# A change to a kernel

A Trainium2 kernel in raw Bass. Each change is traced through the code before it is run; then its result is given, and at the end why.

## The inputs

From the reference program:

~~~python
D_MODEL = 1024
BATCH = 1
SEQ = 1024
DEPTH = 1
D_MIX = D_MODEL
D_POOL = D_MIX // 4
POOL_WINDOWS = (2, 4, 8, 16)
N_POOL_GROUPS = len(POOL_WINDOWS)
POOL_GROUP = D_POOL // N_POOL_GROUPS
D_RWKV = D_MIX - D_POOL
HEAD_SIZE = 64
N_RWKV_HEADS = D_RWKV // HEAD_SIZE
D_DECAY_LORA = 64
D_AAA_LORA = 64
D_GATE_LORA = 128
D_RWKV_IN = 3 * D_RWKV + D_DECAY_LORA + D_AAA_LORA + D_GATE_LORA
D_IN = D_POOL + D_RWKV_IN
N_GROUPS = 4
EXPERTS_PER_GROUP = 8
N_EXPERTS = N_GROUPS * EXPERTS_PER_GROUP
TOP_K = 2
D_EXPERT = D_MODEL // 4
ROW_BLOCK = 128
LN_EPS = 1e-5
LNX_EPS = 64e-5
DEEPNORM_ALPHA = (2.0 * DEPTH) ** 0.25
DEEPNORM_BETA = (8.0 * DEPTH) ** -0.25
DEPTH_2 = 2
CTX_LEN = 256
GRID_W = 64
Q_BLOCK = 128
ROPE_THETA = 10000.0
NORM_EPS = 1e-6
N_MIXERS = 2
GQA_HEADS = 16
GQA_KV_HEADS = 4
GQA_GROUP = GQA_HEADS // GQA_KV_HEADS
GQA_HEAD_DIM = 64
GQA_WIDTH = GQA_HEADS * GQA_HEAD_DIM
GQA_KV_WIDTH = GQA_KV_HEADS * GQA_HEAD_DIM
GQA_CTX_COLS = 2 * GQA_KV_WIDTH
def setup_inputs(seed=0):
    out = dict(first_inputs(seed))
    for name, value in second_inputs(seed + 1).items():
        if name != "x":
            out[name + "_2"] = value
    return out
def setup_inputs(seed=0):
    import zlib
    import numpy as np
    out = dict(_drawn_inputs(seed))
    spreads = {}
    factors = {'w_up': 3.086,
     'a0': 4.536,
     'k_k': 4.469,
     'k_a': 3.454,
     'lnx_b': 8.0,
     'ln1_b': 3.837,
     'router_group_b': 7.924,
     'router_expert_b': 8.0,
     'ln2_b': 5.457,
     'ctx_2': 8.0,
     'c_ctx_2': 3.705,
     'l0_b_mod_2': 8.0,
     'l0_norm_2': 8.0,
     'l0_q_norm_2': 8.0,
     'l0_k_norm_2': 8.0,
     'l1_b_mod_2': 8.0,
     'l1_norm_2': 8.0,
     'l1_kv_a_norm_2': 8.0,
     'l1_q_a_norm_2': 8.0,
     'l1_w_q_b_2': 4.369,
     'l1_q_norm_2': 8.0,
     'l1_k_nope_norm_2': 8.0,
     'l1_k_rope_norm_2': 8.0}
    for name, (base, spread) in spreads.items():
        noise = np.random.default_rng([zlib.crc32(name.encode()), seed]).standard_normal(out[name].shape)
        drawn = base * np.exp(spread * noise) if base else spread * noise
        out[name] = __import__('jax').numpy.asarray(drawn.astype(out[name].dtype))
    for name, factor in factors.items():
        out[name] = (out[name] * factor).astype(out[name].dtype)
    return out
~~~

## The kernel

This version passes the check below. Parts that the changes do not touch are left out, as marked.

~~~python
import itertools
import math
from contextlib import ExitStack
import numpy as np
import concourse.bass as bass
from concourse import mybir
F32 = mybir.dt.float32
I32 = mybir.dt.int32
U32 = mybir.dt.uint32
ALU = mybir.AluOpType
ACT = mybir.ActivationFunctionType
AX = mybir.AxisListType.X
P = 128
S = 1024
D = 1024
NT = S // P
ALPHA = 2.0 ** 0.25
CDEC = math.exp(-0.5)
# ... lines 19 to 56 left out
def rope_tables():
    out = []
    for rot in (64, 32):
        rows = S // 64
        row = np.repeat(np.arange(rows, dtype=np.float32), 64)
        col = np.tile(np.arange(64, dtype=np.float32), rows)
# ... lines 63 to 71 left out
        out.append(np.concatenate([np.cos(ang), sn], axis=-1).astype(np.float32))
    return np.ascontiguousarray(np.concatenate(out, axis=-1))
# ... lines 74 to 86 left out
    def wait_ge(self, sem, value):
        if value > 0 and self.known.get(id(sem), 0) < value:
            self.known[id(sem)] = value
            self.e.wait_ge(sem, value)
# ... lines 91 to 95 left out
        self.sb = ctx.enter_context(nc.sbuf_tensor("sb", [P, SBN], F32))
# ... lines 97 to 122 left out
def weave(a, b):
    a, b, out, seen = list(a), list(b), [], set()
    while a or b:
        if a:
# ... lines 127 to 129 left out
            else:
                out.append(st)
        if b:
# ... lines 133 to 135 left out
            else:
                out.append(b.pop(0))
# ... lines 138 to 142 left out
def mixers(k, a, dr, c_tok):
# ... lines 144 to 185 left out
    at = k.f(at_o, 16 * 384).rearrange("p (u s t) -> p u s t", u=16, s=3)
# ... lines 187 to 190 left out
    G = [k.f(sm_o + 256, 128), k.f(sm_o + 384, 128)]
# ... lines 192 to 202 left out
    dve_out, act_out, pool_out = k.flags("dve_out", "act_out", "pool_out")
# ... lines 204 to 211 left out
    t = dict(raw=FREE, poolout=FREE, mix=FREE, prep_end=[FREE], scan_end=FREE, groups_end=FREE, fin=FREE, yfree=FREE,
             bv=FREE, sam=FREE, ym=FREE, Gu=FREE, G=FREE)
# ... lines 214 to 221 left out
    rows = [("mu_shift", 0, 20), ("w0", 20, 6), ("a0", 26, 6), ("k_k", 32, 6), ("k_a", 38, 6),
            ("r_k", 44, 6), ("lnx_g", 50, 6), ("lnx_b", 56, 6), ("pool_scale", 62, 2)]
    for name, r0, n in rows:
# ... lines 225 to 277 left out
    def pe_program(kind, *x):
# ... lines 279 to 386 left out
        elif kind == "scan_r":
# ... lines 388 to 391 left out
            for n in ("zr", "tok0", "tok1", "G"):
                pe.wait_ge(*t[n])
            if c:
                pe.e.matmul(R[:, 0:128], zr[:, c, 0, :], G[c % 2], start=True, stop=False, skip_group_check=True)
# ... lines 396 to 410 left out
        elif kind == "scan_y":
# ... lines 412 to 420 left out
            if c:
                pe.e.matmul(Y, G[c % 2], zr[:, c, 1, :], start=True, stop=False, skip_group_check=True)
# ... lines 423 to 431 left out
        elif kind == "fin_mean":
# ... lines 433 to 436 left out
            t["mean", half] = summed.at
# ... lines 438 to 553 left out
    def dve_program(kind, *x):
# ... lines 555 to 733 left out
        elif kind == "scan_y":
            f, c = x
            if c < 7:
                g1, gsx = G[(c + 1) % 2], Gs[c % 2]
# ... lines 738 to 750 left out
                free[4] = t["G"] = t["Gu"] = scan_v.at
            t["ymp"] = t["ym"]
        elif kind == "fin_mean":
            f, half = x
            dve.wait_ge(*t["mean", half])
# ... lines 756 to 798 left out
    def pool_ahead(kind, *x):
# ... lines 800 to 807 left out
        elif kind == "scan_r":
            f, c = x
            if 0 < c < 7:
                pool.wait_ge(*t["G"])
                pool.wait_ge(*t["fc"])
                pool.e.tensor_scalar(Gs[c % 2], G[c % 2], fc[:, 16 + c:17 + c], None, ALU.mult).then_inc(*scan_p.up())
# ... lines 814 to 861 left out
        cc_in, act_out = k.flags("cc_in", "act_out")
# ... lines 863 to 906 left out
def out_and_norm(k, a, dr, c_tok):
# ... lines 908 to 933 left out
    product, turned, dve_out, pool_out, evac_a, evac_v = k.flags("product", "turned", "dve_out", "pool_out", "evac_a", "evac_v")
# ... lines 935 to 951 left out
    t["rows"] = row_in.at
# ... lines 953 to 961 left out
    def pe_program(kind, *x):
# ... lines 963 to 983 left out
        elif kind == "route":
            n = x[0]
            pe.wait_ge(*t["hTready"])
            pe.wait_ge(*t["rows"])
# ... lines 988 to 992 left out
    def act_program(kind, *x):
# ... lines 994 to 1000 left out
        elif kind == "modulation":
            made.append(Modulation(k, a, dr))
    def dve_program(kind, *x):
# ... lines 1004 to 1016 left out
        elif kind == "scale":
# ... lines 1018 to 1021 left out
            dve.wait_ge(*t["rows"])
# ... lines 1023 to 1045 left out
def experts(k, a, dr, c_tok, mod):
# ... lines 1047 to 1075 left out
    sp.e.dma_start(dr["rows"].rearrange("(p b) o -> p (b o)", p=P), zero[:, 0:NBLK]).then_inc(*rows_io.up(16))
# ... lines 1077 to 1195 left out
    def pool_scatter(t_dst):
# ... lines 1197 to 1199 left out
        for c in range(16):
            pool.e.indirect_dma_start(
                out=dr["rows"], out_offset=bass.IndirectOffsetOnAxis(ap=desti[:, c:c + 1].bitcast(U32), axis=0),
# ... lines 1203 to 1233 left out
    sp.e.dma_start(rw[0:NBLK, :], dr["rows"].rearrange("(b p) o -> b (p o)", p=P)).then_inc(*rows_io.up(16))
# ... lines 1235 to 1281 left out
    for b in range(NBLK + 1):
        if b < NBLK:
            order.append(("gate", b))
        if b:
            order.append(("hid", b - 1))
        if b < NBLK:
            if b + 1 < NBLK:
                order.append(("turn", b + 1))
            order.append(("up", b))
        if b:
            order.append(("down", b - 1))
# ... lines 1293 to 1302 left out
        elif kind in ("gate", "up"):
# ... lines 1304 to 1460 left out
CTX = 2
NTT = CTX + NT
# ... lines 1463 to 1491 left out
class Feed:
    def __init__(self, k, srcs, xbuf, junk, small, hTs, columns, banks):
# ... lines 1494 to 1499 left out
        self.slot, self.t, self.place = {}, {}, {}
        self.x_in = k.flags("x_in0", "x_in1")
        self.squared, self.mean, self.root, self.divided, self.turned, self.out_v, self.out_a = k.flags(
            "f_squared", "f_mean", "f_root", "f_divided", "f_turned", "f_out_v", "f_out_a")
    def sp_load(self, key):
        s = self.slot[key] = self.loads % 2
# ... lines 1506 to 1509 left out
    def act_square(self, key):
        act, s = self.k.act, self.slot[key]
        act.wait_ge(*self.t["x", key])
        act.wait_ge(*self.junk_free)
        act.wait_ge(*self.squared.at)
        act.e.activation(self.junk, self.x[s], ACT.Square, accum_out=self.small[s]).then_inc(*self.squared.up())
        self.t["sq", key] = self.squared.at
    def dve_mean(self, key):
        s = self.slot[key]
        self.k.dve.wait_ge(*self.t["sq", key])
        dve_inv_rms(self.k, self.small[s], self.small[s], 1.0 / D, self.mean)
        self.t["mean", key] = self.mean.at
    def pool_root(self, key):
        self.k.pool.wait_ge(*self.t["mean", key])
        pool_root(self.k, self.small[self.slot[key]], self.root)
        self.t["root", key] = self.root.at
    def dve_divide(self, key):
        s = self.slot[key]
# ... lines 1528 to 1530 left out
    def pe_turn(self, key, h):
        k, s = self.k, self.slot[key]
        if h == 0:
            self.place[key] = self.turns % len(self.hTs)
# ... lines 1535 to 1542 left out
    def dve_turn(self, key, side):
        k, b, col, p = self.k, self.banks[0], self.columns.cols[side], self.place[key]
# ... lines 1545 to 1551 left out
    def act_turn(self, key, side):
        k, b, col, p = self.k, self.banks[-1], self.columns.cols[side], self.place[key]
# ... lines 1554 to 1567 left out
class Pairs:
# ... lines 1569 to 1596 left out
    def act_exp(self, g, b):
# ... lines 1598 to 1602 left out
        self.t["exp", g, b] = self.expd.at
# ... lines 1604 to 1607 left out
    def pe_turn(self, g, u):
        k, nk = self.k, self.pairs[g][2]
        k.pe.wait_ge(*self.free6)
        for j, x in enumerate(self.part(g, u)):
            b, c = x // nk, x % nk
            k.pe.wait_ge(*self.t["exp", g, b])
# ... lines 1614 to 1640 left out
def gqa(k, a, dr, c_tok):
# ... lines 1642 to 1658 left out
    V = new(2560).rearrange("p (c f) -> p c f", c=NTT)
# ... lines 1660 to 1682 left out
    feed = Feed(k, srcs, xb, jk, small, [hT, ogT], columns, (4, 5))
    kv_in, q_in, g_in, o_in, gates_in, row_in = k.flags("wo_in0", "wo_in1", "wo_in2", "wo_in3", "wo_in4", "par_in")
    res_in, out_st = k.flag("ew_in0"), k.flag("ew_in1")
    product, turned, normed, evac_v, evac_a, rooted, squared = k.flags(
# ... lines 1687 to 1697 left out
    order = [("load", 0), ("load", 1), ("columns",), ("weights",), ("square", 0), ("mean", 0), ("divide", 0), ("turn", 0),
             ("load", 2), ("square", 1), ("mean", 1), ("divide", 1)]
    for i in range(NTT):
        if i + 1 < NTT:
            order += [("turn", i + 1)]
        if i + 3 < NTT:
            order += [("load", i + 3)]
        if i + 2 < NTT:
            order += [("square", i + 2), ("mean", i + 2), ("divide", i + 2)]
# ... lines 1707 to 1712 left out
    order += [("kturn", NTT - 1)]
    def pe_keys(kind, i=None):
# ... lines 1715 to 1717 left out
        elif kind == "kv":
            p = feed.place[i]
# ... lines 1720 to 1734 left out
    def act_keys(kind, i=None):
        if kind == "columns":
            columns.act_load()
        elif kind == "square":
# ... lines 1739 to 1741 left out
        elif kind == "ksquare":
# ... lines 1743 to 1745 left out
            act.e.activation(heads4(tmp[:, 0:256]), heads4(k.bank(i % 2)[:, 0:256]), ACT.Square).then_inc(*squared.up())
            t["ksq"] = squared.at
# ... lines 1748 to 1751 left out
    def dve_keys(kind, i=None):
        if kind == "columns":
            columns.dve_scale()
        elif kind == "mean":
            feed.dve_mean(i)
        elif kind == "divide":
            feed.dve_divide(i)
        elif kind == "turn":
            feed.dve_turn(i, side(i))
        elif kind == "ksquare":
            dve.wait_ge(*t["ksq"])
            dve.e.tensor_reduce(ss[:, 0:4], heads4(tmp[:, 0:256]), AX, ALU.add).then_inc(*normed.up())
            dve.wait_ge(*normed.at)
            dve_inv_rms(k, rs[:, 0:4], ss[:, 0:4], 1.0 / 64, normed)
            t["kmean"] = normed.at
        elif kind == "kscale":
            dve.wait_ge(*t["kroot"])
            dve.wait_ge(*row_in.at)
            dve.wait_ge(*t["kfree", i % 2])
            dve.e.tensor_tensor(heads4(kb(i)), heads4(k.bank(i % 2)[:, 0:256]), bc(rs[:, 0:4], 2, 64), ALU.mult).then_inc(*normed.up())
            t["ksrc"] = normed.at
            dve.wait_ge(*normed.at)
            dve.e.tensor_tensor(heads4(kb(i)), heads4(kb(i)), bc(kn, 1, 4), ALU.mult).then_inc(*normed.up())
            t["k", i] = normed.at
        elif kind == "kadd":
            dve.wait_ge(*t["krot"])
            dve.e.tensor_tensor(heads4(kb(i)), heads4(kb(i)), bc(rope[:, i - CTX, 0:64], 1, 4), ALU.mult).then_inc(*normed.up())
            dve.wait_ge(*normed.at)
            dve.e.tensor_tensor(heads4(kb(i)), heads4(kb(i)), heads4(tmp[:, 256:512]), ALU.add).then_inc(*normed.up())
            t["k", i] = normed.at
        elif kind == "kturn":
            dve.wait_ge(*t["kturn"])
            dve.e.tensor_copy(kT[:, :, P * i:P * i + P], k.bank(6)[:, 0:256].rearrange("p (a t) -> p a t", a=2)).then_inc(*evac_v.up())
            t["kT"] = free[6] = evac_v.at
    def pool_keys(kind, i=None):
        if kind == "mean":
            feed.pool_root(i)
        elif kind == "ksquare":
            pool.wait_ge(*t["kmean"])
            pool_root(k, rs[:, 0:4], rooted)
            t["kroot"] = rooted.at
        elif kind == "kcos":
            pool.wait_ge(*t["k", i])
            pool_rotate(k, heads4(kb(i)), heads4(tmp[:, 256:512]), rope[:, i - CTX, 64:128], 4, 64, rotated)
            t["krot"] = rotated.at
    def sp_keys(kind, i=None):
        if kind == "load":
            feed.sp_load(i)
        elif kind == "weights":
            sp.wait_ge(*columns.loaded)
            sp.e.dma_start(wkv, wv[:, :, 0:512]).then_inc(*kv_in.up(16))
            for s in range(2):
                sp.e.dma_start(gates[s], dr["mod"][0, s, 2 * D:3 * D].partition_broadcast(P)).then_inc(*gates_in.up(16))
            sp.e.dma_start(qn, a["l0_q_norm_2"].partition_broadcast(P)).then_inc(*row_in.up(16))
            sp.e.dma_start(kn, a["l0_k_norm_2"].partition_broadcast(P)).then_inc(*row_in.up(16))
            sp.e.dma_start(rope, a["c_rope"].rearrange("(n p) c -> p n c", p=P)[:, :, 0:128]).then_inc(*row_in.up(16))
        elif kind == "kv" and i in (0, 2, 4):
            sp.wait_ge(*t["kv"])
            if i == 0:
                sp.e.dma_start(wq, wv[:, :, 512:1536]).then_inc(*q_in.up(16))
            elif i == 2:
                sp.e.dma_start(wg, wv[:, :, 1536:2560]).then_inc(*g_in.up(16))
            else:
                for aa in range(2):
                    for b in range(2):
                        sp.e.dma_start(wo[64 * b:64 * b + 64, 4 * aa:4 * aa + 4, :],
                                       a["l0_w_out_2"].rearrange("(a b j d) n -> a b d j n", a=2, b=2, j=4)[aa, b]).then_inc(*o_in.up(16))
    walk(order, pe_keys, act_keys, dve_keys, pool_keys, sp_keys)
    feed.banks = (5,)
    feed.junk, feed.junk_free = tmp, t["k", NTT - 1]
    feed.hTs, feed.h_free = [hT], [product.at]
    t["qb"] = turned.at
    for tok in (normed.at, evac_v.at, evac_a.at, feed.out_v.at, feed.out_a.at):
        pe.wait_ge(*tok)
    for tok in (product.at, turned.at, feed.squared.at):
        sp.wait_ge(*tok)
    dve.wait_ge(*row_in.at)
    dve.e.tensor_scalar(qn, qn, -0.125, None, ALU.mult).then_inc(*normed.up())
    t_qn = normed.at
    st = Pairs(k, NTT, 8, lambda n: CTX if n < CTX else NTT, Pb, mx, rsum)
# ... lines 1832 to 1841 stand in the diff
            out.append([("qe", n, half)])
        return out
    def gate_slots(n):
        out = []
        for half in range(2):
            out += [[("mmg", n, half, kk)] for kk in range(8)] + [[("ge", n, half)]]
        out[1].append(("qsquare", n))
        out[3].append(("qsum", n))
        out[5].append(("qscale", n))
        out[6].append(("qnorm", n))
        if n >= CTX:
            out[12].append(("qcos", n))
            out[13].append(("qadd", n))
        out[-1].append(("silu", n))
        return out
    def out_slots(n):
        out = []
        for half in range(2):
            out += [[("mmo", n, half, kk)] for kk in range(8)] + [[("oe", n, half)]]
        out[-1].append(("store", n))
        return out
    def gate_turns(n):
        return [[("res", n), ("gT", n, 0)], [("gTe", n, 0), ("gT", n, 1)], [("gTe", n, 1)]]
    def joined(*lists):
        out = []
        for steps in lists:
            if out:
                out[-1] = out[-1] + steps[0]
                out += steps[1:]
            else:
# ... lines 1872 to 1891 stand in the diff
            if g + 1 < G:
                n, p, _ = st.pairs[g + 1]
                if p == 0:
                    yield from (s for slot in todo[place * len(todo) // max(last, 1):] for s in slot)
                    todo, place, last = window(n), 0, sum(places(x) for x in range(g, g + 8))
                yield ("score", g + 1)
            if g > 0:
# ... lines 1899 to 1906 stand in the diff
                        yield ("pturn", g, u)
# ... lines 1908 to 1913 stand in the diff
        for tok in ready:
            pe.wait_ge(*tok)
        pe.wait_ge(*free[5])
        ins = pe.e.matmul(k.bank(5), lhs[:, kk, :], w[:, kk, 512 * half:512 * half + 512], start=kk == 0, stop=kk == 7)
        if kk == 7:
            ins.then_inc(*product.up())
            t["mm"] = product.at
    def pe_score(g):
        n, p, nk = st.pairs[g]
        aa, j = p // 4, p % 4
        if g:
            pe.wait_ge(*st.t["exp", g - 1, 1])
        pe.wait_ge(*t["qT", n, aa])
        pe.wait_ge(*t["kT"])
        pieces = [(0, 0, 256), (1, 0, 256)] if nk == CTX else [(0, 0, 512), (1, 256, 768), (0, 1024, 1280), (1, 768, 1280), (0, 512, 1024), (1, 0, 256)]
        for x, (b, lo, hi) in enumerate(pieces):
            hs = slice(64 * b, 64 * b + 64)
            if x == 5:
                pe.wait_ge(*shared.at)
            ins = pe.e.matmul(k.ps[:, 1280 * b + lo:1280 * b + hi], qT[hs, aa, j, :], kT[hs, aa, lo:hi], start=True, stop=True, skip_group_check=True)
            if x == 2:
                ins.then_inc(*shared.up())
        ins.then_inc(*st.scored.up())
        st.t["scored", g] = st.scored.at
    def pe_program(kind, *x):
        if kind == "score":
            pe_score(*x)
        elif kind == "pturn":
            st.pe_turn(*x)
        elif kind == "weigh":
            aa = st.pairs[x[0]][1] // 4
            st.pe_weigh(x[0], lambda c, b: V[:, c, 128 * aa + 64 * b:128 * aa + 64 * b + 64])
        elif kind == "qturn":
            n, aa = x
            pe.wait_ge(*t["q", n])
            pe.wait_ge(*free[5])
            for j in range(4):
                ins = pe.e.transpose(k.bank(5)[:, 128 * j:128 * j + 128], qb[:, 512 * aa + 128 * j:512 * aa + 128 * j + 128], ident)
            ins.then_inc(*turned.up())
            t["qturn"] = t["qb"] = turned.at
        elif kind == "turnh":
            feed.pe_turn(*x)
        elif kind == "mmq":
            n, half, kk = x
            pe_product(hT, wq, half, kk, (q_in.at, feed.t["v", n], feed.t["a", n]))
        elif kind == "mmg":
            n, half, kk = x
            pe_product(hT, wg, half, kk, (g_in.at,))
            feed.h_free[0] = t["mm"]
        elif kind == "gT":
            n, h = x
            pe.wait_ge(*t["gate/sum", n, h])
            pe.wait_ge(*free[5])
            for j in range(4):
                kk = 4 * h + j
                ins = pe.e.transpose(k.bank(5)[:, 128 * j:128 * j + 128], gs[n % 2][:, 128 * kk:128 * kk + 128], ident)
            ins.then_inc(*turned.up())
            t["gturn"] = t["gs", n % 2] = turned.at
        elif kind == "mmo":
            n, half, kk = x
            pe_product(ogT, wo, half, kk, (o_in.at, t["gTe"]))
            t["ogT"] = t["mm"]
# ... lines 1976 to 1982 stand in the diff
            act.wait_ge(*st.t["pv", g])
            act.wait_ge(*t["OT", h])
            act.e.activation(OT[:, 4 * h:4 * h + 4, :], k.bank(7).rearrange("p (j t) -> p j t", j=4), ACT.Copy).then_inc(*evac_a.up())
            st.free7 = t["O", n, h] = evac_a.at
        elif kind == "square":
            feed.act_square(*x)
        elif kind == "turne" and x[1]:
            feed.act_turn(x[0], side(x[0]))
        elif kind == "qsquare":
            act.wait_ge(*t["qe"])
            act.wait_ge(*feed.junk_free)
            act.e.activation(t3, q3, ACT.Square).then_inc(*squared.up())
            t["qsq"] = squared.at
        elif kind == "silu":
            n = x[0]
            act.wait_ge(*t["ge"])
            act.e.activation(gs[n % 2], gs[n % 2], ACT.Silu).then_inc(*gated.up())
            t["gate", n] = gated.at
# ... lines 2001 to 2007 stand in the diff
            dve.wait_ge(*st.t["exp", g, 1])
            dve.e.reciprocal(rin[:, 8 * h:8 * h + 8], rsum[:, 8 * h:8 * h + 8]).then_inc(*normed.up())
            t["1/sum"] = normed.at
        elif kind == "gTe":
            n, h = x
            dve.wait_ge(*t["gturn"])
            dve.wait_ge(*t["O", n, h])
            dve.wait_ge(*t["ogT"])
            dve.e.tensor_tensor(ogT[:, 4 * h:4 * h + 4, :], OT[:, 4 * h:4 * h + 4, :], k.bank(5).rearrange("p (j t) -> p j t", j=4), ALU.mult).then_inc(*evac_v.up())
            t["gTe"] = t["OT", h] = free[5] = evac_v.at
        elif kind == "qTe":
            n, aa = x
            dve.wait_ge(*t["qturn"])
            last = 8 * n - 1 if aa else 8 * n - 5
            if last >= 0:
                dve.wait_ge(*st.t["scored", last])
            dve.e.tensor_copy(qT[:, aa, :, :], k.bank(5).rearrange("p (j t) -> p j t", j=4)).then_inc(*evac_v.up())
            t["qT", n, aa] = free[5] = evac_v.at
        elif kind == "mean":
            feed.dve_mean(*x)
        elif kind == "divide":
            feed.dve_divide(*x)
        elif kind == "turne" and not x[1]:
            feed.dve_turn(x[0], side(x[0]))
        elif kind == "qe":
            n, half = x
            dve.wait_ge(*t["mm"])
            dve.wait_ge(*t["qb"])
            dve.e.tensor_copy(q3[:, 8 * half:8 * half + 8, :].rearrange("p (j b) d -> p b j d", b=2),
                              k.bank(5).rearrange("p (b j d) -> p b j d", b=2, j=4)).then_inc(*evac_v.up())
            t["qe"] = free[5] = evac_v.at
        elif kind == "ge":
            n, half = x
            dve.wait_ge(*t["mm"])
            dve.wait_ge(*t["gs", n % 2])
            dve.e.tensor_copy(gs[n % 2][:, 512 * half:512 * half + 512].rearrange("p (j b d) -> p b j d", b=2, j=4),
                              k.bank(5).rearrange("p (b j d) -> p b j d", b=2, j=4)).then_inc(*evac_v.up())
            t["ge"] = free[5] = evac_v.at
        elif kind == "qsum":
            dve.wait_ge(*t["qsq"])
            dve.e.tensor_reduce(ss, t3, AX, ALU.add).then_inc(*normed.up())
            dve.wait_ge(*normed.at)
            dve_inv_rms(k, rs, ss, 1.0 / 64, normed)
            t["qmean"] = normed.at
        elif kind == "qscale":
            dve.wait_ge(*t["qroot"])
            dve.e.tensor_tensor(q3, q3, bc(rs, 2, 64), ALU.mult).then_inc(*normed.up())
            t["qscaled"] = normed.at
        elif kind == "qnorm":
            n = x[0]
            dve.wait_ge(*t["qscaled"])
            dve.wait_ge(*t_qn)
            dve.e.tensor_tensor(q3, q3, bc(qn, 1, 16), ALU.mult).then_inc(*normed.up())
            t["q", n] = feed.junk_free = normed.at
        elif kind == "qcos":
            n = x[0]
            dve.wait_ge(*t["qrot"])
            dve.e.tensor_tensor(q3, q3, bc(rope[:, n - CTX, 0:64], 1, 16), ALU.mult).then_inc(*normed.up())
            t["qcos"] = normed.at
        elif kind == "qadd":
            n = x[0]
            dve.wait_ge(*t["qcos"])
            dve.e.tensor_tensor(q3, q3, t3, ALU.add).then_inc(*normed.up())
            t["q", n] = feed.junk_free = normed.at
        elif kind == "oe":
            n, half = x
# ... lines 2074 to 2079 stand in the diff
    def pool_program(kind, *x):
        if kind == "consume":
            n, h, g = x
            v = gs[n % 2][:, 512 * h:512 * h + 512].rearrange("p (i d) -> p i d", i=8)
            pool.wait_ge(*t["1/sum"])
            pool.wait_ge(*t["gate", n])
            pool.e.tensor_tensor(v, v, bc(rin[:, 8 * h:8 * h + 8], 2, 64), ALU.mult).then_inc(*rooted.up())
            t["gate/sum", n, h] = rooted.at
        elif kind == "mean":
            feed.pool_root(*x)
        elif kind == "qsum":
            pool.wait_ge(*t["qmean"])
            pool_root(k, rs, rooted)
            t["qroot"] = rooted.at
        elif kind == "qnorm" and x[0] >= CTX:
            pool.wait_ge(*t["q", x[0]])
            pool_rotate(k, q3, t3, rope[:, x[0] - CTX, 64:128], 16, 64, rotated)
            t["qrot"] = rotated.at
        elif kind == "store":
            pool.wait_ge(*t["oe"])
            pool.wait_ge(*t["res"])
            pool.e.tensor_tensor(jk, jk, tmp, ALU.add).then_inc(*rooted.up())
            feed.junk_free = t["sum"] = rooted.at
    def sp_program(kind, *x):
        if kind == "load":
            feed.sp_load(*x)
        elif kind == "res":
            sp.wait_ge(*t["out"])
            sp.e.dma_start(jk, srcs[x[0]]).then_inc(*res_in.up(16))
            t["res"] = res_in.at
        elif kind == "store":
            sp.wait_ge(*t["sum"])
            sp.e.dma_start(dsts[x[0]], jk).then_inc(*out_st.up(16))
            t["out"] = out_st.at
    walk(everything(), pe_program, act_program, dve_program, pool_program, sp_program)
def mla(k, a, dr, out, c_tok):
    pe, act, dve, pool, sp = k.pe, k.act, k.dve, k.pool, k.sp
    free = k.free
    ident = k.f(C_ID, 128)
    o = O_P1
    def take(n):
        nonlocal o
        o += n
        return o - n
    def new(n):
        return k.f(take(n), n)
    kvaT = new(2560).rearrange("p (k t) -> p k t", k=2)
    qaT = new(3072).rearrange("p (k t) -> p k t", k=3)
    G = new(8192).rearrange("p (n d) -> p n d", n=8)
    big = take(15360)
    wi = k.f(big, 8 * 1696).rearrange("p (k n) -> p k n", k=8)
    kT = k.f(big, 10240, 96).rearrange("p (h t) -> p h t", h=8)
    V = k.f(big + 10240, 5120).rearrange("p (c f) -> p c f", c=NTT)
    wo = [new(1024) for _ in range(4)] + [k.f(big + 1024 * i, 1024) for i in range(4)]
    ph_o = take(4352 + 5120)
    wkb = k.f(ph_o, 2048).rearrange("p (k n) -> p k n", k=2)
    wqb = k.f(ph_o + 2048, 2304).rearrange("p (k n) -> p k n", k=3)
    Pb = [k.f(ph_o + 4352, 2560), k.f(ph_o + 6912, 2560)]
    OT = new(512).rearrange("p (j t) -> p j t", j=4)
    qk = new(1024)
    tmp = new(1024)
    q_T = new(1024)
    gate = new(1024)
    kr = new(320).rearrange("p (c d) -> p c d", c=NTT)
    rope = new(512).rearrange("p (n c) -> p n c", n=8)
    cols = [new(16).rearrange("p (q k) -> p q k", q=2) for _ in range(2)]
    qn, knn, krn = new(96), new(64), new(32)
    kvn, qan = new(256), new(384)
    rs, ss, mx, rsum, rin = (new(16) for _ in range(5))
    small = [new(1), new(1)]
    xb = [k.f(ph_o, 1024), k.f(ph_o + 1024, 1024)]
    hT = k.f(ph_o + 2048, 1024).rearrange("p (k t) -> p k t", k=8)
    jk = k.f(ph_o + 3072, 1024)
    res = [k.f(ph_o, 1024), k.f(ph_o + 1024, 1024)]
    yo = [k.f(ph_o + 2048, 1024), k.f(ph_o + 3072, 1024)]
    ctxv = dr["ctx1"].rearrange("(n p) d -> n p d", p=P)
    x2v = dr["x2"].rearrange("(n p) d -> n p d", p=P)
    srcs = [ctxv[0], ctxv[1]] + [x2v[i] for i in range(NT)]
    wv = a["l1_w_in_2"].rearrange("(p k) n -> p k n", k=8)
    wov = a["l1_w_out_2"].rearrange("(k p) n -> k p n", p=P)
# ... lines 2160 to 2163 left out
    feed = Feed(k, srcs, xb, jk, small, [hT, q_T.rearrange("p (k t) -> p k t", k=8)], columns, (4, 5))
    kv_in, q_in, g_in, row_in, gates_in = k.flags("wo_in0", "wo_in1", "wo_in2", "par_in", "wo_in4")
    o_in, o2_in, wk_in, wq_in = k.flags("wo_in3", "wo_in5", "wo_in6", "wo_in7")
    product, turned, normed, evac_v, evac_a, rooted, squared = k.flags(
# ... lines 2168 to 2176 left out
    order = [("load", 0), ("load", 1), ("columns",), ("weights",), ("square", 0), ("mean", 0), ("divide", 0), ("weights2",),
             ("turn", 0), ("load", 2), ("square", 1), ("mean", 1), ("divide", 1)]
    for i in range(NTT):
        if i + 1 < NTT:
            order += [("turn", i + 1)]
        if i + 3 < NTT:
            order += [("load", i + 3)]
        if i + 2 < NTT:
            order += [("square", i + 2), ("mean", i + 2), ("divide", i + 2)]
# ... lines 2186 to 2188 left out
        if i == NTT - 2:
# ... lines 2190 to 2193 left out
    order += [("latturn", NTT - 1)]
    def pe_latents(kind, i=None):
# ... lines 2196 to 2198 left out
        elif kind == "product":
            p = feed.place[i]
# ... lines 2201 to 2239 left out
    def act_latents(kind, i=None):
        if kind == "columns":
            columns.act_load()
        elif kind == "square":
# ... lines 2244 to 2251 left out
        elif kind == "kvsquare":
            act.wait_ge(*t["kvp"])
            act.wait_ge(*t["sq"])
            act.e.activation(tmp[:, 0:256], k.bank(0)[:, 0:256], ACT.Square, accum_out=ss[:, 0:1]).then_inc(*squared.up())
            t["kvsq"] = squared.at
        elif kind == "krsquare":
# ... lines 2258 to 2260 left out
            act.e.activation(one(tmp[:, 512:544]), one(k.bank(0)[:, 256:288]), ACT.Square).then_inc(*squared.up())
            t["krsq"] = squared.at
        elif kind == "qasquare":
            act.wait_ge(*t["qap"])
            act.wait_ge(*t["kr"])
            act.e.activation(tmp[:, 0:384], k.bank(1)[:, 0:384], ACT.Square, accum_out=ss[:, 2:3]).then_inc(*squared.up())
            t["qasq"] = squared.at
        elif kind == "silu":
            act.wait_ge(*t["gp"])
            act.e.activation(G[:, i - CTX, :], k.ps[:, 1024:2048], ACT.Silu).then_inc(*gated.up())
            t["G"] = free[2] = gated.at
    def dve_latents(kind, i=None):
        if kind == "columns":
            columns.dve_scale()
        elif kind == "mean":
            feed.dve_mean(i)
        elif kind == "divide":
# ... lines 2278 to 2284 left out
        elif kind == "kvsquare":
            dve.wait_ge(*t["kvsq"])
            dve_inv_rms(k, rs[:, 0:1], ss[:, 0:1], 1.0 / 256, normed)
            t["mean"] = normed.at
# ... lines 2289 to 2297 left out
        elif kind == "krsquare":
# ... lines 2299 to 2302 left out
            t["mean"] = normed.at
# ... lines 2304 to 2318 left out
        elif kind == "qasquare":
            dve.wait_ge(*t["qasq"])
            dve_inv_rms(k, rs[:, 2:3], ss[:, 2:3], 1.0 / 384, normed)
            t["mean"] = normed.at
# ... lines 2323 to 2330 left out
    def pool_latents(kind, i=None):
        if kind == "mean":
            feed.pool_root(i)
        elif kind in ("kvsquare", "krsquare", "qasquare"):
            j = ("kvsquare", "krsquare", "qasquare").index(kind)
            pool.wait_ge(*t["mean"])
# ... lines 2337 to 2342 left out
    def sp_latents(kind, i=None):
        if kind == "load":
# ... lines 2345 to 2359 left out
        elif kind == "weights3":
            for tok in (product.at, feed.turned.at, feed.squared.at, feed.t["v", NTT - 1], feed.t["a", NTT - 1]):
# ... lines 2362 to 2371 left out
    end1 = [product.at, turned.at, feed.turned.at, normed.at, evac_v.at, evac_a.at, gated.at, feed.out_v.at, feed.out_a.at, feed.squared.at]
# ... lines 2373 to 2388 left out
    def queries(hh, n):
# ... lines 2390 to 2396 left out
        yield from rest(2)
        yield ("qsum", n)
        yield from rest(2)
# ... lines 2400 to 2402 left out
        yield from rest(3)
        yield ("qadd", hh, n)
        yield None
    def q_turn(hh, n, half):
        yield ("qturn", hh, n, half)
        yield None
        yield ("qTe", hh, n, half)
        yield None
    def keys(hh):
        bg = queries(hh, 0)
        for c in range(NTT):
# ... lines 2414 to 2416 left out
            if c:
                yield from (("kscale", c - 1), ("vcopy", c - 1))
            yield from (("ksquare", c), ("ksum", c))
            for _ in range(3):
                yield from slots(bg)
        if hh == 0:
            yield ("wk", 1)
        yield ("kturn", NTT - 2)
        yield from (("kscale", NTT - 1), ("vcopy", NTT - 1))
        yield from (s for s in bg if s)
        yield from (s for s in q_turn(hh, 0, 0) if s)
        yield ("kturn", NTT - 1)
    def pe_program(kind, *x):
# ... lines 2430 to 2462 left out
        elif kind == "qturn":
# ... lines 2464 to 2469 left out
            t["qturn"] = turned.at
        elif kind == "score":
            pe_score(t["st"], *x)
        elif kind == "pturn":
# ... lines 2474 to 2477 left out
        elif kind == "gT":
# ... lines 2479 to 2481 left out
            for j in range(4):
                c0 = 512 * hh + 128 * j
                ins = pe.e.transpose(k.bank(5)[:, 128 * j:128 * j + 128], G[:, n, c0:c0 + 128], ident)
            ins.then_inc(*turned.up())
            t["gturn"] = turned.at
    def pe_score(st, g, b, x):
        n, p, _ = st.pairs[g]
        h = 2 * p + b
        if g:
            pe.wait_ge(*st.t["exp", g - 1, b])
            if (b, x) == (0, 2):
                pe.wait_ge(*st.t["exp", g - 1, 1])
# ... lines 2494 to 2499 left out
    def act_program(kind, *x):
# ... lines 2501 to 2507 left out
        elif kind == "ksquare":
# ... lines 2509 to 2513 left out
            act.e.activation(key_square(c), key_source(c)[:, :, 0:64], ACT.Square).then_inc(*squared.up())
            t["ksq", c] = squared.at
# ... lines 2516 to 2522 left out
        elif kind == "qTe" and x[2]:
            act_turn_out(*x)
        elif kind == "qsquare":
            act.wait_ge(*t["qe"])
            act.wait_ge(*t["tmp"])
            act.e.activation(t8, q8, ACT.Square).then_inc(*squared.up())
            t["qsq"] = squared.at
        elif kind == "exp":
            t["st"].act_exp(*x)
        elif kind == "pturn" and x[1]:
# ... lines 2533 to 2539 left out
    def act_turn_out(hh, n, half):
        act.wait_ge(*t["qturn"])
# ... lines 2542 to 2544 left out
        t["qk"] = t["qturn"]
    def dve_turn_out(hh, n, half):
        dve.wait_ge(*t["qturn"])
# ... lines 2548 to 2550 left out
        t["qk"] = t["qturn"]
    def dve_program(kind, *x):
# ... lines 2553 to 2607 left out
        elif kind == "qTe" and not x[2]:
# ... lines 2609 to 2611 left out
        elif kind == "pturn" and not x[1]:
            t["st"].dve_turn(*x)
        elif kind == "consume":
            hh, n, g = x
            dve.wait_ge(*t["st"].t["exp", g, 1])
# ... lines 2617 to 2619 left out
        elif kind == "gTe":
# ... lines 2621 to 2623 left out
            dve.e.tensor_tensor(G[:, n, 512 * hh:512 * hh + 512].rearrange("p (j t) -> p j t", j=4), OT,
                                k.bank(5).rearrange("p (j t) -> p j t", j=4), ALU.mult).then_inc(*evac_v.up())
            t["og"] = t["OT"] = free[5] = evac_v.at
    def pool_program(kind, *x):
# ... lines 2628 to 2649 left out
        elif kind == "consume":
            hh, n, g = x
            v = G[:, n, 512 * hh:512 * hh + 512].rearrange("p (i d) -> p i d", i=8)
            pool.wait_ge(*t["1/sum"])
            pool.wait_ge(*t["G"])
# ... lines 2655 to 2663 left out
    def finish(hh, n, seen):
        while seen["consumed"] < n + 1:
            yield None
        yield from rest(2)
# ... lines 2668 to 2671 left out
    def window(hh, n, seen):
        yield from q_turn(hh, n, 1)
        if n:
            yield from finish(hh, n - 1, seen)
        if n + 1 < NT:
            yield from queries(hh, n + 1)
            while seen["scored"] < 4 * n + 1:
                yield None
            yield from q_turn(hh, n + 1, 0)
    def attention(hh):
# ... lines 2682 to 2684 left out
        for g in range(-1, G_):
            more = g + 1 < G_
            if more and st.pairs[g + 1][1] == 0:
                yield from (s for s in bg if s)
                bg = window(hh, st.pairs[g + 1][0], seen)
                if g < 0:
                    for _ in range(2):
                        yield from slots(bg)
            for u in range(6):
                if g >= 0 and u != 3:
                    yield ("pturn", g, u - u // 4)
                if more:
                    yield ("score", g + 1, u // 3, u % 3)
                if g >= 0:
                    yield from slots(bg)
            if more:
                seen["scored"] = g + 1
                yield from (("exp", g + 1, 0), ("exp", g + 1, 1))
            if g >= 0:
                yield from slots(bg)
# ... lines 2705 to 2708 left out
                for _ in range(3):
                    yield from slots(bg)
        yield from (s for s in bg if s)
        yield from (s for s in finish(hh, NT - 1, seen) if s)
# ... lines 2713 to 2715 left out
    for hh in range(2):
# ... lines 2717 to 2721 left out
        st = t["st"] = Pairs(k, NT, 4, lambda n: NTT, Pb, mx, rsum)
# ... lines 2723 to 2727 left out
        free[0] = free[1] = free[2] = free[3] = free[4] = st.t["exp", 4 * NT - 1, 1]
# ... lines 2729 to 2737 left out
    def pe_out(kind, i):
# ... lines 2739 to 2742 left out
        for half in range(2):
            pe.wait_ge(*free[2 * s + half])
            for kk in range(8):
                ins = pe.e.matmul(k.bank(2 * s + half), G[:, i, P * kk:P * kk + P], wo[kk][:, 512 * half:512 * half + 512], start=kk == 0, stop=kk == 7)
# ... lines 2747 to 2791 left out
def program(nc, a, out):
    dr = {}
    for name, shape in (("mix", [8, P, S]), ("h", [S, D]), ("rows", [NBLK * P, 1]), ("ys", [NBLK * P, D]), ("x1", [S, D]), ("x2", [S, D]),
# ... lines 2795 to 2810 left out
def kernel(**inputs):
    import numpy as _np
    import concourse.bacc as _bacc
    from concourse import mybir as _mybir
    from concourse.bass_utils import run_bass_kernel_spmd as _run
# ... lines 2816 to 2827 left out
~~~

## The check

Each version is built for the chip and then run in the instruction-level simulator with its race detector on. The run must end, and the outputs must be finite and agree with the reference within bounds. A version can fail by a data race, a semaphore race, a deadlock, NaN or inf, wrong values, a read of memory that it has not written, or a refusal by the build. The simulator fills memory that was never written with NaN and refuses most reads of bytes that still belong to an earlier tile.

## Change 1, to the kernel above

~~~diff
--- before.py
+++ after.py
@@ -1832,10 +1832,8 @@
     st.p_free = [product.at, product.at]
     for h in range(2):
         t["OT", h] = FREE
-    def rows_of(n):
-        return [[("square", n)], [("mean", n)], [("divide", n)]]
     def query_slots(n):
-        out = [[("turnh", n, 0)], [("turne", n, 0), ("turnh", n, 1)], [("turne", n, 1)]]
+        out = [[("turnh", n, 0)], [], [("turne", n, 0), ("turnh", n, 1)], [], [("turne", n, 1)]]
         for half in range(2):
             for kk in range(8):
                 out.append([("mmq", n, half, kk)])
@@ -1872,20 +1870,29 @@
                 out += steps
         return out
     def window(n):
-        turn1, turn0 = [[("qturn", n, 1)], [("qTe", n, 1)]], [[("qturn", n + 1, 0)], [("qTe", n + 1, 0)]]
-        rows = [[("load", n + 2)] if n + 2 < NTT else []] + rows_of(n + 1) if n + 1 < NTT else [[]]
-        if n == 0:
-            return rows + joined(turn1, query_slots(n + 1), gate_slots(n + 1), turn0)
+        turn1, turn0 = [[("qturn", n, 1)], [], [("qTe", n, 1)]], [[("qturn", n + 1, 0)], [], [("qTe", n + 1, 0)]]
         if n + 1 == NTT:
-            return joined(turn1, [[]] * 12, gate_turns(n - 1), out_slots(n - 1))
-        q, o = query_slots(n + 1), out_slots(n - 1)
-        return rows + joined(turn1, q[:12], gate_turns(n - 1), q[12:], gate_slots(n + 1), o[:9], turn0, o[9:])
+            out = joined(turn1, [[]] * 12, gate_turns(n - 1), out_slots(n - 1))
+        elif n == 0:
+            out = joined(turn1, query_slots(n + 1), gate_slots(n + 1), turn0)
+        else:
+            q, o = query_slots(n + 1), out_slots(n - 1)
+            out = joined(turn1, q[:14], gate_turns(n - 1), q[14:], gate_slots(n + 1), o[:9], turn0, o[9:])
+        if n + 2 < NTT:
+            out[0].append(("load", n + 2))
+            for place, name in ((-16, "square"), (-13, "mean"), (-9, "divide")):
+                out[place].append((name, n + 2))
+        return out
     def places(g):
         return max(st.parts(g), 2) if g >= 0 else 2
+    def exp_at(g, b):
+        return 1 + b if places(g) > 2 else 0
     def everything():
         G = len(st.pairs)
         yield from (("load", 0), ("load", 1))
-        for slot in rows_of(0) + joined(query_slots(0), gate_slots(0), [[("qturn", 0, 0)], [("qTe", 0, 0)]]):
+        for n in range(2):
+            yield from (("square", n), ("mean", n), ("divide", n))
+        for slot in joined(query_slots(0), gate_slots(0), [[("qturn", 0, 0)], [("qTe", 0, 0)]]):
             yield from slot
         todo, place, last = [], 0, 0
         for g in range(-1, G + 1):
@@ -1899,8 +1906,6 @@
                 yield ("weigh", g - 1)
                 if (g - 1) % 4 == 3:
                     yield ("consume", st.pairs[g - 1][0], (g - 1) // 4 % 2, g - 1)
-            if g + 1 < G:
-                yield from (("exp", g + 1, 0), ("exp", g + 1, 1))
             if g < G:
                 for u in range(places(g)):
                     if g >= 0 and u < st.parts(g):
@@ -1908,6 +1913,10 @@
                     for slot in todo[place * len(todo) // last:(place + 1) * len(todo) // last]:
                         yield from slot
                     place += 1
+                    if g + 1 < G and u == exp_at(g, 0):
+                        yield ("exp", g + 1, 0)
+                    if g + 1 < G and u == exp_at(g, 1):
+                        yield ("exp", g + 1, 1)
         for slot in joined(gate_turns(NTT - 1), out_slots(NTT - 1)):
             yield from slot
     def pe_product(lhs, w, half, kk, ready):
@@ -1976,7 +1985,7 @@
     def act_program(kind, *x):
         if kind == "exp":
             st.act_exp(*x)
-        elif kind == "pturn" and x[1] > 1:
+        elif kind == "pturn" and x[1] < 2:
             st.act_turn(*x)
         elif kind == "consume":
             n, h, g = x
@@ -2001,7 +2010,7 @@
     def dve_program(kind, *x):
         if kind == "score":
             st.dve_max(*x)
-        elif kind == "pturn" and x[1] < 2:
+        elif kind == "pturn" and x[1] > 1:
             st.dve_turn(*x)
         elif kind == "consume":
             n, h, g = x
@@ -2074,6 +2083,7 @@
             hs = slice(512 * half, 512 * half + 512)
             dve.wait_ge(*t["mm"])
             dve.wait_ge(*feed.junk_free)
+            dve.wait_ge(*feed.squared.at)
             dve.wait_ge(*gates_in.at)
             dve.e.tensor_tensor(tmp[:, hs], k.bank(5), gates[side(n)][:, hs], ALU.mult).then_inc(*evac_v.up())
             t["oe"] = free[5] = evac_v.at
~~~

### Trace

1. The diff, hunk by hunk.
 - `rows_of` goes. `query_slots` gains two empty slots, giving 5 + 18 = 23.
 - `window(n)`: the row work moves from the window's head for tile n+1 to its tail for tile n+2, at list places -16 (square), -13 (mean) and -9 (divide). The load of n+2 goes in slot 0. `turn1` and `turn0` grow to three slots. Touched: `feed.x[s]`, `small[s]`, junk (`tmp`), `feed.squared`, bank 5 timing.
 - `exp_at`, prologue: tiles 0 and 1 are squared, averaged and divided before the first turn.
 - The two `exp` steps move from before the `pturn` loop to inside it.
 - `pturn` evacuations: u < 2 go to ACT, u > 1 to DVE (bank 6).
 - `oe` gains `dve.wait_ge(*feed.squared.at)`.

2. Prologue. Loads 0 and 1 take slots 0 and 1. Square 0, mean 0, divide 0, then the same for 1. `act_square` waits `self.squared.at`, so the two writes of the junk are ordered. Then `qsquare` 0 writes `t3` on ACT after `t["qe"]`. DVE issued `feed.dve_mean(1)`, which waits `t["sq", 1]`, before `qe`, so square 1 is behind `qe` as well. Closed by `act.wait_ge(*t["qe"])`.

3. Slot of x and small. In window n, tile n+1 is turned (its data was divided one window earlier) and load n+2 goes to slot n%2, whose tile n was turned in window n-1. The waits of `sp_load` are left out, but the order of the steps is right: the turn of tile n comes before load n+2. `small[n%2]` was read by divide n, a window or more earlier, ahead of that turn. In window 0 tile 0's turns are in the prologue. No fault is visible here.

4. Steady windows, n = 1..7. The tail is `gate_slots(n+1)`, `o[:9]`, `turn0`, `o[9:]`, and `joined` merges end slots. `o[9:]` fills -9..-1, with -9 also holding `qTe`; -10 is empty; -11 holds `o[8]`, which is `oe` half 0, and `qturn`. Hence `o[j]` for j < 9 is at -19 + j, and -16 is `o[3]`. The square therefore stands before `oe` half 0 and after `qadd` or `qnorm` of tile n+1. `feed.junk_free` at that moment is that last `normed` token, so reads of `t3` are over. `oe` half 0 then writes `tmp`. Does it come after the square? Yes: the added `dve.wait_ge(*feed.squared.at)` orders it. Mean is at -13 and divide at -9; neither touches `tmp`. The live interval from `oe` half 0 to `store` has no square in it. Closed.

5. Window 0 has a different tail, since there is no `o`: `joined(turn1, query_slots(1), gate_slots(1), turn0)`. Length: 3 + 23 + 18 + 3 - 3 = 44. `turn0[2]` is -1, `turn0[1]` is -2, and -3 is gate slot 17 merged with `turn0[0]`. Gate slot j is at j - 20. So -16 is gate slot 4.
 The slots of tile 1's q work: `out[1].append(("qsquare", n))`, `out[3].append(("qsum", n))`, `out[5]` qscale, `out[6]` qnorm. The square of tile 2 therefore sits one slot after `qsum` of tile 1 and before its `qnorm`.

6. Who holds the buffer there? ACT `qsquare` writes `t3`; DVE `qsum` reads it: `dve.wait_ge(*t["qsq"])`, then `dve.e.tensor_reduce(ss, t3, AX, ALU.add)`. Is `t3` the feed's junk? The junk is `tmp`, set by `feed.junk, feed.junk_free = tmp, t["k", NTT - 1]`. The line that defines `t3` is left out. The printed code treats them as one storage: `qsquare` waits `feed.junk_free` before writing `t3`, `qnorm` and `qadd` set `feed.junk_free` when the q work ends, and `oe` waits the same token before writing `tmp`. `t3` is 16 x 64 = 1024 values, the width of `tmp`. The overlap is strongly indicated.

7. What does ACT wait for in square 2? `self.t["x", 2]`, `self.junk_free` and `self.squared.at`. At that point of the trace `junk_free` was last set by `qnorm` of tile 0 in the prologue; tile 1's `qnorm` comes two slots later. `t["x", 2]` is a load issued at slot 0 of the window. `feed.squared.at` is square 1. None follows the reduce of tile 1.

8. Could another ACT wait between `qsquare` 1 and square 2 order it by a chain? For nk = 2 `places` is probably 2 (the body of `parts` is left out), so `last` = 16. Boundaries 44p//16: place 9 holds 24..26, place 10 holds 27..29. `qsquare` is slot 25, `qsum` 27, square 28. Place 9 is g = 3, u = 1; `exp_at` gives 0, so its exps came earlier. Then for g = 4: score 5, weigh 3, consume (0, 0, 3), pturn (4, 0), all emitted before `qsum`. ACT's waits there are on PE products and transposes and on `OT`; none can depend on a DVE instruction that comes later in DVE's stream. The exps of g = 5 follow the slots of place 10. Between `qsum` and square 2 there are only PE products in the slots. Even with another split, a chain would need an ACT wait on DVE work after the reduce, and the two slots are adjacent.

9. So ACT may write `tmp` while, or before, DVE reduces it. The reduce cannot start before `qsq`, and ACT proceeds on its own queue. The Trainium skill's architecture page says that the engines run in parallel and are ordered only by semaphores. ACT write and DVE read of the same SBUF bytes are unordered: a data race on every schedule, as far as the detector is concerned. If it were realised, `ss` of tile 1 would be a sum of squares of x, giving wrong q norms.

10. Remaining places. Exp move: for nk = 10, 20 transposes give probably 5 parts, and exp (g+1, 0) follows u = 1, while part 2 would still hold chunks 8 and 9 of head 0. Does that overwrite P? `Pb` is handed over with two `p_free` entries; if the buffers alternate by g, exp g+1 writes the other one. The lines of `act_exp` are left out, so this stays undecided but not indicated. Deadlock: `pe_score(g+1)` waits `exp` of g, emitted in the preceding iteration, so no cycle is seen. The `pturn` swap only exchanges the two copying engines, and PE waits `self.free6`.

11. Bank 5 with the new empty slots: each product waits `free[5]`, and `qTe` sets it. Closed.

12. Weighing: steady windows close through the new wait in `oe`, but that wait protects only `oe`. Window 0's square at gate slot 4 lands inside the life of `t3` with a stale `junk_free`. That fault is certain in the issue order and is met early in attention. The forecast is a data race between ACT's square of tile 2 and DVE's `tensor_reduce` of tile 1, with the left-out definition of `t3` the main doubt.

Verdict before the run: it fails with a data race (chance of passing: 9 in 100).

### Result

The version failed with a data race.

~~~text
RaceCondition: Single-core race (core 0)
WRITE(sb) without proper synchronization with prior op READ(sb) which is DVE instruction #1456, but this WRITE is only synchronized with DVE instructions through #1453.
Prior Instruction I-13464 : DVE TensorReduce wait:S[act_out]>=120 out=[dt.float32@sb_set+52628:[[53000, 128], [1, 16]]] in=[dt.float32@sb_set+45284:[[53000, 128], [64, 16], [1, 64]]] op=AluOpType.add axis=AxisListType.X  update:S[dve_out]++1
Current Instruction I-13472 : ACT Activation wait:S[f_squared]>=12 out=[dt.float32@sb_set+45284:[[53000, 128], [1, 1024]], dt.float32@sb_set+52692:[[53000, 128], [1, 1]]] in=[dt.float32@sb_set+41188:[[53000, 128], [1, 1024]], 0, 1, 0] func=ActivationFunctionType.Square  update:S[f_squared]++1
~~~

## Trying a fix

Steps 5 to 9 found this: in window 0, ACT's square I-13472 writes sb+45284 while DVE reduce #1456 reads it; its waits reach only #1453. Place -16 must fall after tile 1's `qnorm`, which renews `feed.junk_free`; an earlier release would break `pool_rotate`'s use in later tiles.

~~~diff
--- before.py
+++ after.py
@@ -1882,5 +1882,5 @@
             out[0].append(("load", n + 2))
             for place, name in ((-16, "square"), (-13, "mean"), (-9, "divide")):
-                out[place].append((name, n + 2))
+                out[place if n else place + 4].append((name, n + 2))
         return out
     def places(g):
~~~

In window 0 the square moves to gate slot 8, two after `qnorm`, so `act_square` waits on a `normed` count behind the reduce. Mean and divide keep their spacing at slots 11 and 15, ahead of tile 2's turn. Later windows keep place -16, after `qadd` and before `oe`. The remaining risk is a later fault that this race hid, in the moved `exp` steps or the swapped copies, whose bodies are left out. Chance of passing: 85 in 100.

The patched version passed the check.

The run confirms that moving window 0's row work clears the reported race and uncovers no other; the patched version was not run on a chip. The patch cures the fault: it adds no wait, keeps every hunk, and gives up four slots of tile 2's lead in window 0. By the code, also setting `feed.junk_free` after the reduce in `qsum` would order the square at place -16, so that place need not fall after `qnorm`; this was not run. Nor would that added release break later tiles in this order, as the try says: `qnorm` already sets the token before `pool_rotate`, and `qadd` renews it before any step reads it. No hunk was tested alone.

## Why change 1 failed

The deciding rule comes from the code and the message: the square must wait for the last reader of `t3`. Before the change, `rows_of(n + 1)` ran at the window's head, before that tile's `qsquare`, so `feed.junk_free` was fresh. By the Trainium skill's architecture page, engines run in parallel and only semaphores order them, so a chip could get a wrong `ss`; not run.

The trace in hindsight. The forecast was right, by the reported cause. Steps 5 to 7 decided it, and they hold; recounted, so do `o[j]` at -19 + j in step 4 and, given the guess for `parts`, places 9 and 10 in step 8. Steps 4 and 12 credit the added wait in `oe` with ordering it after the square, but `dve_mean` at -13 already makes DVE wait for the same count of `feed.squared` before `oe` half 0 at -11, so the added wait is not what closes those windows.

Step 6 inferred the overlap of `t3` and `tmp` from a left-out line; the equal offset 45284 settles it. Step 8 guessed `parts` for the short pairs, and the message bears out that no chain covers the reduce. Step 10 rested on left-out lines for `Pb` and `act_exp`; the patched version keeps the moved exps and passes, so the check does not object to them there.

To carry over. When a step that writes a shared scratch buffer is placed by a fixed offset from the end of several differently composed lists, count the offset in each list and check that the buffer's free token is renewed after the last reader and before the new writer is emitted, or that another wait orders the writer after that reader.
